# A change to a kernel

A Trainium2 kernel in Tile. Each change is traced through the code before it is run; then its result is given, and at the end why.

## The inputs

From the reference program:

~~~python
D_MODEL = 1024
BATCH = 1
SEQ = 128
DEPTH = 1
DEC_BATCH = 1
DEC_SEQ = 512
PAST_LEN = 128
GRID_W = 64
N_FOURIER_GROUPS = 4
FOURIER_GROUP_W = 128
D_FOURIER = N_FOURIER_GROUPS * FOURIER_GROUP_W
N_HEADS = 4
DK_HEAD = 128
DV_HEAD = 256
DK_TOT = N_HEADS * DK_HEAD
DV_TOT = N_HEADS * DV_HEAD
GATE_RANK = 16
GATE_TEMP = 16.0
CHUNK = 32
D_FF = 2816
N_MOD = 9
RMS_EPS = 1e-6
POS_BASE = 10000.0
IN_COLS = D_FOURIER + 2 * DK_TOT + 2 * DV_TOT + 2 * GATE_RANK + 2 * D_MODEL
kernel_name = "hybrid_fnet_gla_macaron_dit_step"
_drawn_inputs = setup_inputs
def setup_inputs(seed: int = 0) -> dict:
    key = jax.random.key(seed)
    ks = jax.random.split(key, 32)
    L, D = DEPTH, D_MODEL
    def nrm(k, shape, scale):
        return jax.random.normal(k, shape, jnp.float32) * scale
    def gain(k, shape):
        return 1.0 + 0.02 * jax.random.normal(k, shape, jnp.float32)
    st_shape = (DEC_BATCH, L, N_HEADS, DK_HEAD, DV_HEAD)
    return {
        "x_prompt": nrm(ks[0], (BATCH, SEQ, D), 1.0),
        "x_sample": nrm(ks[1], (DEC_BATCH, DEC_SEQ, D), 1.0),
        "state_gla_fwd": nrm(ks[2], st_shape, 1.0),
        "state_gla_bwd": nrm(ks[3], st_shape, 1.0),
        "c": nrm(ks[4], (DEC_BATCH, D), 1.0),
        "c_ctx": nrm(ks[5], (D,), 1.0),
        "w_ada": nrm(ks[6], (L, D, N_MOD * D), D ** -0.5),
        "b_ada": nrm(ks[7], (L, N_MOD * D), 0.02),
        "norm_ffn1": gain(ks[8], (L, D)),
        "w_ffn1_gate": nrm(ks[9], (L, D, D_FF), D ** -0.5),
        "w_ffn1_up": nrm(ks[10], (L, D, D_FF), D ** -0.5),
        "w_ffn1_down": nrm(ks[11], (L, D_FF, D), D_FF ** -0.5),
        "norm_mix": gain(ks[12], (L, D)),
        "w_in": nrm(ks[13], (L, D, IN_COLS), D ** -0.5),
        "w_alpha_fwd": nrm(ks[14], (L, GATE_RANK, DK_TOT), GATE_RANK ** -0.5),
        "b_alpha_fwd": nrm(ks[15], (L, DK_TOT), 0.1),
        "w_alpha_bwd": nrm(ks[16], (L, GATE_RANK, DK_TOT), GATE_RANK ** -0.5),
        "b_alpha_bwd": nrm(ks[17], (L, DK_TOT), 0.1),
        "gla_norm": gain(ks[18], (L, DV_TOT)),
        "w_proj_fourier": nrm(ks[19], (L, D_FOURIER, D), D_FOURIER ** -0.5),
        "w_proj_gla": nrm(ks[20], (L, DV_TOT, D), DV_TOT ** -0.5),
        "w_out": nrm(ks[21], (L, D, D), D ** -0.5),
        "norm_ffn2": gain(ks[22], (L, D)),
        "w_ffn2_gate": nrm(ks[23], (L, D, D_FF), D ** -0.5),
        "w_ffn2_up": nrm(ks[24], (L, D, D_FF), D ** -0.5),
        "w_ffn2_down": nrm(ks[25], (L, D_FF, D), D_FF ** -0.5),
        "final_norm": gain(ks[26], (D,)),
    }
def setup_inputs(seed=0):
    import zlib
    import numpy as np
    out = dict(_drawn_inputs(seed))
    spreads = {}
    factors = {'state_gla_fwd': 58.955,
     'state_gla_bwd': 49.054,
     'norm_ffn1': 6.811,
     'norm_mix': 3.625,
     'gla_norm': 34.552,
     'norm_ffn2': 20.63,
     'final_norm': 7.837,
     'b_alpha_bwd': 2.691}
    for name, (base, spread) in spreads.items():
        noise = np.random.default_rng([zlib.crc32(name.encode()), seed]).standard_normal(out[name].shape)
        drawn = base * np.exp(spread * noise) if base else spread * noise
        out[name] = __import__('jax').numpy.asarray(drawn.astype(out[name].dtype))
    for name, factor in factors.items():
        out[name] = (out[name] * factor).astype(out[name].dtype)
    return out
~~~

## The kernel

This version passes the check below. Parts that the changes do not touch are left out, as marked.

~~~python
from contextlib import ExitStack, nullcontext
import concourse.bass as bass
import concourse.tile as tile
from concourse import mybir
from concourse._compat import with_exitstack
F32 = mybir.dt.float32
F32R = mybir.dt.float32r
U32 = mybir.dt.uint32
AF = mybir.ActivationFunctionType
ALU = mybir.AluOpType
P = 128
D = 1024
KD = 8
NL = 512
NC = 128
N = NL + NC
NH = N // 2
TT = N // P
DFF = 2816
H = 4
DV = 256
EPS = 1e-6
C_F, C_Q, C_K, C_V, C_R, C_A, C_G = 0, 512, 1024, 1536, 2560, 3584, 3616
NPAGES = 26
NBLK = 10
M1, M2 = 2, 4
PARTS = (4, 6, 6, 6)
@with_exitstack
def trunk_kernel(ctx: ExitStack, tc: tile.TileContext, I, O):
    nc = tc.nc
    V, S, G, T, SP = nc.vector, nc.scalar, nc.gpsimd, nc.tensor, nc.sync
    const = ctx.enter_context(tc.tile_pool(name="const", bufs=1))
    pgs = ctx.enter_context(tc.tile_pool(name="pgs", bufs=NPAGES))
    wraw = ctx.enter_context(tc.tile_pool(name="wraw", bufs=2))
    wspl = ctx.enter_context(tc.tile_pool(name="wspl", bufs=NBLK))
    small = ctx.enter_context(tc.tile_pool(name="small", bufs=2))
    pssm = ctx.enter_context(tc.tile_pool(name="pssm", bufs=2, space=bass.MemoryType.PSUM))
    banks = ctx.enter_context(ExitStack())
    ppool = {}
    def psum(wide):
        banks.close()
        ppool.clear()
        uid[0] += 1
        for name, n in (("mm", 2), ("sc", 1)) if wide else (("pb", 6),):
            ppool[name] = banks.enter_context(tc.tile_pool(name=f"{name}{uid[0]}", bufs=n, space=bass.MemoryType.PSUM))
    dpool = ctx.enter_context(tc.tile_pool(name="dpool", bufs=1, space=bass.MemoryType.DRAM))
    uid = [0]
    psum(True)
    def pin(start):
        last = {}
        for i in nc.cur_bb.bb.instructions[start:]:
            prev = last.get(i.engine)
            if prev is not None:
                tc.add_manual_dep(i, prev, mybir.DependencyInfo(mybir.DependencyClass.NoSync,
                                                                mybir.DependencyReason.DATA), reason="pin")
            last[i.engine] = i.name
    def mark():
        return len(nc.cur_bb.bb.instructions)
    def page(dt=F32):
        uid[0] += 1
        return pgs.tile([P, 2, N], dt, tag="pg", name=f"pg{uid[0]}")
    def mm_ps():
        uid[0] += 1
        return ppool["mm"].tile([P, 2, 512], F32, tag="mm", name=f"mm{uid[0]}")
    def sc_ps():
        uid[0] += 1
        return ppool["sc"].tile([P, 2, 512], F32, tag="sc", name=f"sc{uid[0]}")
    def pb_ps():
        uid[0] += 1
        return ppool["pb"].tile([P, 512], F32, tag="pb", name=f"pb{uid[0]}")
    def out_ps():
        return [pb_ps(), pb_ps()] if "pb" in ppool else mm_ps()
    def bank(ps, hf):
        return ps[hf] if isinstance(ps, list) else ps[:, hf, :]
    def sm_ps():
        uid[0] += 1
        return pssm.tile([P, 512], F32, tag="sm", name=f"sm{uid[0]}")
    def sm_tile(shape, tag, dt=F32):
        uid[0] += 1
        return small.tile(shape, dt, tag=tag, name=f"{tag}{uid[0]}")
    def load(w, r0, nk, c0, cols):
        uid[0] += 1
        raw = wraw.tile([P, 2048], F32, tag="wraw", name=f"wraw{uid[0]}")
        v = raw[:, 0:nk * cols].rearrange("p (k c) -> p k c", k=nk)
        SP.dma_start(out=v, in_=w[r0:r0 + nk * P, c0:c0 + cols].rearrange("(k p) c -> p k c", p=P))
        return v
    def split(hi, lo, src, eng=V):
        S.activation(out=hi, in_=src, func=AF.Copy)
        eng.tensor_tensor(out=lo, in0=src, in1=hi.bitcast(F32), op=ALU.subtract)
    def block():
        uid[0] += 1
        return wspl.tile([P, 2, 512], F32R, tag="wspl", name=f"wspl{uid[0]}")
    def wsplit(src, new=block, room=512):
        nk, cols = src.shape[1], src.shape[2]
        per = room // cols
        his, los = [], []
        for k in range(0, nk, per):
            n = min(per, nk - k)
            t = new()
            hi = t[:, 0, 0:n * cols].rearrange("p (k c) -> p k c", k=n)
            lo = t[:, 1, 0:n * cols].rearrange("p (k c) -> p k c", k=n)
            split(hi, lo, src[:, k:k + n, :])
            his += [hi[:, i, :] for i in range(n)]
            los += [lo[:, i, :] for i in range(n)]
        return his, los
    def gemm_part(ps, w, acts, k, hf, nk):
        for ti, (a, b) in enumerate(((0, 0), (0, 1), (1, 0))):
            T.matmul(out=bank(ps, hf)[:, 0:NH], lhsT=w[a][k], rhs=acts[k][:, b, hf * NH:(hf + 1) * NH],
                     start=(k == 0 and ti == 0), stop=(k == nk - 1 and ti == 2))
    def gemm_w(ps, w, acts, hfs=(0, 1)):
        nk = len(acts)
        for k in range(nk):
            for ti, (a, b) in enumerate(((0, 0), (0, 1), (1, 0))):
                for hf in hfs:
                    T.matmul(out=bank(ps, hf)[:, 0:NH], lhsT=w[a][k], rhs=acts[k][:, b, hf * NH:(hf + 1) * NH],
                             start=(k == 0 and ti == 0), stop=(k == nk - 1 and ti == 2))
    def gemm_group(pss, ws, acts, hfs, hooks):
        nk = KD
        for k in range(nk):
            for ps, w in zip(pss, ws):
                for h in hfs:
                    gemm_part(ps, w, acts, k, h, nk)
            if k in hooks:
                hooks[k]()
    def ps_flat(ps):
        return ps[:, :, 0:NH]
    def halves(ap):
        return ap.rearrange("p (h n) -> p h n", h=2)
    def mm3(out, lhs, rhs, start=True, stop=True):
        T.matmul(out=out, lhsT=lhs[0], rhs=rhs[0], start=start, stop=False)
        T.matmul(out=out, lhsT=lhs[0], rhs=rhs[1], start=False, stop=False)
        T.matmul(out=out, lhsT=lhs[1], rhs=rhs[0], start=False, stop=stop)
    ident = const.tile([P, P + 1], F32, name="ident")
    SP.dma_start(out=ident, in_=I["k_id"])
# ... lines 135 to 147 left out
    vecT = const.tile([P, 128], F32, name="vecT")
    V.tensor_copy(vecT[:, 0:r], ps[:, 0:r])
    cs = const.tile([P, KD, 32], F32, name="cs")
# ... lines 151 to 153 left out
    negh = const.tile([P, 8], F32, name="negh")
    V.memset(negh, -0.5)
    eps = const.tile([P, 1], F32, name="eps")
    V.memset(eps, EPS)
    mod = const.tile([P, 9, KD, 2], F32, name="mod")
    def ada_load(i, t0=0, nt=KD):
        cols = nt * P
        kp = D // cols
        out = []
        for k0 in range(0, KD, kp):
            raw = page().rearrange("p a n -> p (a n)")[:, 0:D].rearrange("p (k c) -> p k c", k=kp)
            SP.dma_start(out=raw, in_=I["w_ada"][k0 * P:(k0 + kp) * P, i * D + t0 * P:i * D + t0 * P + cols]
                         .rearrange("(k p) c -> p k c", p=P))
            out += [raw[:, k, :] for k in range(kp)]
        return out
    def ada(i, raws, t0=0, nt=KD):
        ada_post(ada_mm(raws, nt), i, t0, nt)
    def ada_mm(raws, nt):
        ps = sm_ps()
        for k in range(KD):
            ada_step(ps, k, raws[k], nt)
        return ps
    def ada_step(ps, k, raw, nt):
        wv = raw.rearrange("p (t j c) -> p j t c", j=4, c=32)
        for j in range(4):
            T.matmul(out=ps[32 * j:32 * j + 32, 0:nt * 32].rearrange("p (t c) -> p t c", c=32),
                     lhsT=cs[:, k, :], rhs=wv[:, j], start=(k == 0), stop=(k == KD - 1), tile_position=(0, 32 * j))
    def ada_post(ps, i, t0, nt):
        tmp = sm_tile([P, KD * 32], "junk")
        V.transpose(out=tmp[:, 0:nt * 32], in_=ps[:, 0:nt * 32])
        c0 = vr["b_ada"] + i * KD + t0
        V.tensor_tensor(out=mod[:, i, t0:t0 + nt, :], in0=tmp[:, 0:nt * 32].rearrange("p (t c) -> p t c", c=32)[:, :, 0:2],
                        in1=vecT[:, c0:c0 + nt].unsqueeze(2).broadcast_to([P, nt, 2]), op=ALU.add)
    gsc = {}
    def make_gsc(stage, norm, t0=0, nt=KD):
        if stage not in gsc:
            gsc[stage] = const.tile([P, KD, 2], F32, name=f"gsc{stage}")
        c0 = vr[norm] + t0
        g = vecT[:, c0:c0 + nt].unsqueeze(2).broadcast_to([P, nt, 2])
        V.scalar_tensor_tensor(out=gsc[stage][:, t0:t0 + nt], in0=mod[:, 3 * stage + 1, t0:t0 + nt], scalar=1.0, in1=g,
                               op0=ALU.add, op1=ALU.mult)
# ... lines 195 to 199 left out
    X = [xpg[k // 2][:, k % 2, :] for k in range(KD)]
# ... lines 201 to 207 left out
    def tok_turn(t):
        ps = mm_ps().rearrange("p a (k n) -> p (a k) n", n=P)
        for k in range(KD):
            T.transpose(out=ps[:, k, :], in_=xin[t][:, k * P:(k + 1) * P], identity=ident)
        return ps
# ... lines 213 to 229 left out
    def tok_fold(t):
        sq = xin[t].rearrange("p (k n) -> p k n", k=KD)
        if t == 4:
            V.tensor_tensor(out=sq[:, 0:4], in0=sq[:, 0:4], in1=sq[:, 4:8], op=ALU.add)
        V.tensor_tensor(out=sq[:, 0:2], in0=sq[:, 0:2], in1=sq[:, 2:4], op=ALU.add)
        V.tensor_tensor(out=sq[:, 0], in0=sq[:, 0], in1=sq[:, 1], op=ALU.add)
    def tok_stats(ts):
        n = len(ts)
        ps = sm_ps()
        for i, t in enumerate(ts):
            sq = xin[t].rearrange("p (k n) -> p k n", k=KD)
            T.matmul(out=ps[:, i:i + 1], lhsT=sq[:, 0, :], rhs=ones1, start=True, stop=True)
        ms = sm_tile([P, 8], "ms")
        S.activation(out=ms[:, 0:n], in_=ps[:, 0:n], func=AF.Identity, scale=1.0 / D, bias=eps)
        rs = sm_tile([P, 8], "rs")
        G.tensor_tensor(out=rs[:, 0:n], in0=ms[:, 0:n], in1=negh[:, 0:n], op=ALU.pow)
        return rs
    def tok_widen(rs, n):
        rb = sm_tile([P, N], "g")[:, 0:n * P].rearrange("p (t c) -> p t c", t=n)
        V.tensor_copy(rb, rs[:, 0:n].unsqueeze(2).broadcast_to([P, n, P]))
        return rb
    def tok_spread(rb, n, dst):
        ps = sm_ps()
        for i in range(n):
            T.matmul(out=ps[:, i * P:(i + 1) * P], lhsT=rb[:, i, :], rhs=ident, start=True, stop=True)
        S.activation(out=dst, in_=ps[:, 0:n * P], func=AF.Copy)
    GB = 64
    NG = NH // GB
    HSEG = (((0, 0, NH),), ((0, NH, NL), (1, NL, N)))
    class Norm:
        def __init__(self, stage, full=False):
            self.stage, self.F = stage, [] if full else None
            self.acc = page()
            self.hs = []
            self.rs = [None, None]
        def add(self, X, k, hf):
            a, b = hf * NH, (hf + 1) * NH
            if k == 0:
                S.activation(out=self.acc[:, 0, a:b], in_=X[k][:, a:b], func=AF.Square)
            else:
                sq = sm_tile([P, NH], "sqh")
                S.activation(out=sq, in_=X[k][:, a:b], func=AF.Square)
                V.tensor_tensor(out=self.acc[:, 0, a:b], in0=self.acc[:, 0, a:b], in1=sq, op=ALU.add)
        def stats(self, hf):
            a = hf * NH
            ps = sm_ps()
            for g in range(NG):
                T.matmul(out=ps[0:GB, g:g + 1], lhsT=self.acc[:, 0, a + g * GB:a + (g + 1) * GB], rhs=ones1,
                         start=True, stop=True)
            ms = sm_tile([P, 8], "ms")
            V.tensor_scalar(out=ms[0:GB, 0:NG], in0=ps[0:GB, 0:NG], scalar1=1.0 / D, scalar2=EPS,
                            op0=ALU.mult, op1=ALU.add)
            self.rs[hf] = sm_tile([P, 8], "rs")
            G.tensor_tensor(out=self.rs[hf][0:GB, 0:NG], in0=ms[0:GB, 0:NG], in1=negh[0:GB, 0:NG], op=ALU.pow)
        def spread(self, hf):
            rb = sm_tile([P, N], "t")[0:GB, 0:NG * P].rearrange("p (g c) -> p g c", g=NG)
            V.tensor_copy(rb, self.rs[hf][0:GB, 0:NG].unsqueeze(2).broadcast_to([GB, NG, P]))
            self.R = sm_ps()
            for g in range(NG):
                T.matmul(out=self.R[:, g * GB:(g + 1) * GB], lhsT=rb[:, g, :], rhs=ident[0:GB, 0:GB], start=True, stop=True)
        def apply(self, X, hf, ks=range(KD)):
            g, sh = gsc[self.stage], mod[:, 3 * self.stage]
            for k in ks:
                if len(self.hs) <= k:
                    self.hs.append(page(F32R))
                    if self.F is not None and k < KD // 2:
                        self.F.append(page())
                h = self.hs[k]
                t = sm_tile([P, NH], "hn")
                for r, a, b in HSEG[hf]:
                    o = a - hf * NH
                    V.scalar_tensor_tensor(out=t[:, o:o + b - a], in0=X[k][:, a:b], scalar=g[:, k, r:r + 1],
                                           in1=self.R[:, o:o + b - a], op0=ALU.mult, op1=ALU.mult)
                    S.activation(out=h[:, 0, a:b], in_=t[:, o:o + b - a], func=AF.Identity, bias=sh[:, k, r:r + 1])
                if self.F is not None:
                    f = self.F[k % (KD // 2)][:, k // (KD // 2), :]
                    for r, a, b in HSEG[hf]:
                        o = a - hf * NH
                        S.activation(out=f[:, a:b], in_=t[:, o:o + b - a], func=AF.Identity, bias=sh[:, k, r:r + 1])
                for r, a, b in HSEG[hf]:
                    o = a - hf * NH
                    V.scalar_tensor_tensor(out=h[:, 1, a:b], in0=t[:, o:o + b - a], scalar=sh[:, k, r:r + 1],
                                           in1=h[:, 0, a:b].bitcast(F32), op0=ALU.add, op1=ALU.subtract)
    def add_gated(ps, gate, X, k, hf):
        for r, a, b in HSEG[hf]:
            o = a - hf * NH
            V.scalar_tensor_tensor(out=X[k][:, a:b], in0=bank(ps, hf)[:, o:o + b - a], scalar=gate[:, k, r:r + 1],
                                   in1=X[k][:, a:b], op0=ALU.mult, op1=ALU.add)
    def halved(wd, r0, acts, gate, X, each, mid, cut=NH):
        nk = len(acts)
        late = []
        def flush():
            while late:
                late.pop(0)()
        for hf, c0, c1 in ((0, 0, cut), (1, cut, N)):
            for mp in range(4):
                rd = load(wd, r0, nk, mp * 256, 256)
                for m in range(2):
                    k = 2 * mp + m
                    w = wsplit(rd[:, :, m * P:(m + 1) * P])
                    ps = pb_ps() if "pb" in ppool else mm_ps()[:, hf, :]
                    for i in range(nk):
                        for ti, (a, b) in enumerate(((0, 0), (0, 1), (1, 0))):
                            T.matmul(out=ps[:, 0:c1 - c0], lhsT=w[a][i], rhs=acts[i][:, b, c0:c1],
                                     start=(i == 0 and ti == 0), stop=(i == nk - 1 and ti == 2))
                    flush()
                    for r, a, b in ((0, c0, min(c1, NL)), (1, NL, c1)):
                        if a < b:
                            V.scalar_tensor_tensor(out=X[k][:, a:b], in0=ps[:, a - c0:b - c0], scalar=gate[:, k, r:r + 1],
                                                   in1=X[k][:, a:b], op0=ALU.mult, op1=ALU.add)
                    late.append(lambda k=k, hf=hf: each(k, hf))
                    if hf == 1 and k in mid:
                        late.append(mid[k])
        flush()
    def even(h):
        return h[:, :, 0:NH]
    def odd(h):
        return h[:, :, NH:N]
    class Act7:
        def __init__(self, hs, F):
            n = len(hs) // 2
            pt = [page(F32R) for _ in range(n)]
            p4 = [page(F32R) for _ in range((n + 1) // 2)]
            self.b11 = [even(h) for h in hs[:n]]
            self.b21 = [even(h) for h in hs[n:]]
            self.b22 = [odd(h) for h in hs[n:]]
            self.t1 = [odd(h) for h in hs[:n]]
            self.t2 = [even(p) for p in pt]
            self.t3 = [odd(p) for p in pt]
            self.t4 = [(even, odd)[k % 2](p4[k // 2]) for k in range(n)]
            self.n = n
            self.f = [[F[k + i * n][:, c:c + NH] for i in range(2) for c in (0, NH)] for k in range(n)]
        def each(self, step):
            for k in range(self.n):
                step(k)
        def sum13(self, k, eng=G):
            f11, f12, f21, f22 = self.f[k]
            G.tensor_tensor(out=f11, in0=f12, in1=f11, op=ALU.subtract)
            eng.tensor_tensor(out=f12, in0=f22, in1=f12, op=ALU.subtract)
        def sum2(self, k):
            f11, f12, f21, f22 = self.f[k]
            V.tensor_tensor(out=f22, in0=f22, in1=f11, op=ALU.subtract)
        def sum4(self, k, eng=G):
            f11, f12, f21, f22 = self.f[k]
            eng.tensor_tensor(out=f21, in0=f21, in1=f22, op=ALU.subtract)
        def put1(self, k, eng=V):
            split(self.t1[k][:, 0, :], self.t1[k][:, 1, :], self.f[k][0], eng)
        def put2(self, k, eng=V):
            split(self.t2[k][:, 0, :], self.t2[k][:, 1, :], self.f[k][3], eng)
        def put3(self, k, eng=V):
            split(self.t3[k][:, 0, :], self.t3[k][:, 1, :], self.f[k][1], eng)
        def put4(self, k, eng=V):
            split(self.t4[k][:, 0, :], self.t4[k][:, 1, :], self.f[k][2], eng)
    def paired(pages):
        return [p[:, i, :] for i in range(2) for p in pages]
    class Pair7:
        def __init__(self, raw, act, take):
            n = self.n = raw.shape[1] // 2
            self.a11, self.a12, self.a21, self.a22 = [raw[:, k:k + n, c:c + P] for c in (0, P) for k in (0, n)]
            self.act, self.take = act, take
            self.w, self.p, self.s = {}, {}, set()
        def block(self):
            n = self.n
            return block()[:, :, 0:n * P].rearrange("p s (k c) -> p s k c", k=n)
        def sum(self, i):
            if i in self.s:
                return
            self.s.add(i)
            if i == 7:
                self.weights(1)
                G.tensor_tensor(out=self.a11, in0=self.a11, in1=self.a21, op=ALU.subtract)
            if i == 5:
                self.sum(7)
                G.tensor_tensor(out=self.a21, in0=self.a21, in1=self.a22, op=ALU.add)
            if i == 6:
                self.sum(5)
                self.weights(4)
                G.tensor_tensor(out=self.a22, in0=self.a22, in1=self.a11, op=ALU.subtract)
            if i == 3:
                self.sum(6)
                self.weights(2)
                G.tensor_tensor(out=self.a12, in0=self.a12, in1=self.a22, op=ALU.subtract)
        def weights(self, i):
            if i in self.w:
                return
            self.sum(i)
            self.w[i] = self.block()
            src = {1: self.a11, 2: self.a12, 3: self.a12, 4: self.a22, 5: self.a21, 6: self.a22, 7: self.a11}[i]
            split(self.w[i][:, 0], self.w[i][:, 1], src)
        def product(self, i):
            self.weights(i)
            a = self.act
            x = {1: a.b11, 2: a.b21, 3: a.b22, 4: a.t4, 5: a.t1, 6: a.t2, 7: a.t3}[i]
            self.p[i] = pb_ps()[:, 0:NH]
            for k in range(self.n):
                for ti, (s, t) in enumerate(((0, 0), (0, 1), (1, 0))):
                    T.matmul(out=self.p[i], lhsT=self.w[i][:, s, k, :], rhs=x[k][:, t, :], start=(k == 0 and ti == 0),
                             stop=(k == self.n - 1 and ti == 2))
        def begin(self):
            self.product(1)
            self.product(2)
            self.take.c11(self.p[1], self.p[2])
        def end(self):
            self.product(7)
            self.product(4)
            self.product(6)
            self.take.uv(self.p[6], self.p[7])
            self.take.c21(self.p[4])
            self.product(5)
            self.take.c22(self.p[5])
            self.product(3)
            self.take.c12(self.p[3])
        def run(self):
            self.begin()
            self.end()
    class Take:
        def c11(self, p1, p2):
            self.x0, self.x1 = self.out()
            self.u, self.v = [sm_tile([P, NH], t) for t in ("hn", "sqh")]
            S.activation(out=self.u, in_=p1, func=AF.Copy)
            V.tensor_tensor(out=self.x0[:, 0:NH], in0=self.u, in1=p2, op=ALU.add)
        def uv(self, p6, p7):
            V.tensor_tensor(out=self.u, in0=self.u, in1=p6, op=ALU.add)
            self.mixed = V.tensor_tensor(out=self.v, in0=self.u, in1=p7, op=ALU.add)
        def c21(self, p4):
            V.tensor_tensor(out=self.x1[:, 0:NH], in0=self.v, in1=p4, op=ALU.add)
        def c22(self, p5):
            V.tensor_tensor(out=self.x1[:, NH:N], in0=self.v, in1=p5, op=ALU.add)
            V.tensor_tensor(out=self.u, in0=self.u, in1=p5, op=ALU.add)
            self.done(1)
        def c12(self, p3):
            self.last = V.tensor_tensor(out=self.x0[:, NH:N], in0=self.u, in1=p3, op=ALU.add)
            self.done(0)
        def out(self):
            return [sm_tile([P, N], self.tag) for _ in range(2)]
    class TakeGate(Take):
        tag = "g"
        def done(self, i):
            x = self.x1 if i else self.x0
            S.activation(out=x, in_=x, func=AF.Silu)
    class TakeUp(Take):
        tag = "t"
        def __init__(self, gate, hid):
            self.g, self.hid, self.h = gate, hid, [None, None]
        def done(self, i):
            x, g = (self.x1, self.g.x1) if i else (self.x0, self.g.x0)
            G.tensor_tensor(out=x, in0=x, in1=g, op=ALU.mult)
            self.h[i] = page(F32R)
            split(self.h[i][:, 0, :], self.h[i][:, 1, :], x)
            if i == 0:
                self.hid += self.h
    def ffn(hs, F, wg, wu, wd, gate, X, entry, each, mid, parts, fill=lambda: None, first=None, cut=NH):
        def swiglu(pg, pu):
            g = sm_tile([P, N], "g")
            t = sm_tile([P, N], "t")
            for hf in range(2):
                c = slice(hf * NH, (hf + 1) * NH)
                S.activation(out=g[:, c], in_=bank(pg, hf)[:, 0:NH], func=AF.Silu)
                V.tensor_tensor(out=t[:, c], in0=bank(pu, hf)[:, 0:NH], in1=g[:, c], op=ALU.mult)
            return t
        def keep(t, hid):
            h = page(F32R)
            split(h[:, 0, :], h[:, 1, :], t)
            hid.append(h)
        f0 = 0
        late = []
        def down(f0, nf, hid, take):
            per = KD // nf * 2
            for m in range(KD):
                if m % per == 0:
                    rd = load(wd, f0 * P, nf, m * P, per * P)
                with tc.issue_after((take.mixed if m < M2 else take.last).ins) if m >= M1 else nullcontext():
                    w = wsplit(rd[:, :, m % per * P:(m % per + 1) * P])
                pd = out_ps()
                gemm_w(pd, w, hid)
                for hf in range(2):
                    add_gated(pd, gate, X, m, hf)
        for nf in parts:
            hid = []
            for f in range(f0, f0 + nf, 2):
                if f == 0:
                    w = first
                    if w is None:
                        rg = load(wg, 0, KD, 0, 256)
                        ru = load(wu, 0, KD, 0, 256)
                        w = [wsplit(raw[:, :, i * P:(i + 1) * P]) for i in range(2) for raw in (rg, ru)]
                    p = [out_ps() for _ in range(3)]
                    entry(p, w)
                    m1 = mark()
                    act = Act7(hs, paired(F))
                    tg = TakeGate()
                    pair = Pair7(load(wg, 0, KD, 2 * P, 256), act, tg)
                    act.each(act.sum13)
                    t = swiglu(p[0], p[1])
                    pair.weights(1)
                    pair.weights(2)
                    act.each(act.put3)
                    keep(t, hid)
                    pu = out_ps()
                    gemm_w(pu, w[3], hs)
                    act.each(act.sum2)
                    pair.sum(5)
                    act.each(act.sum4)
                    pair.weights(7)
                    act.each(act.put4)
                    pair.weights(4)
                    t = swiglu(p[2], pu)
                    act.each(act.put2)
                    pair.begin()
                    pair.weights(6)
                    keep(t, hid)
                    act.each(act.put1)
                    pair.weights(5)
                    pin(m1)
                    fill()
                else:
                    if pair:
                        pair.end()
                        pair = None
                    else:
                        tg = TakeGate()
                        Pair7(load(wg, 0, KD, f * P, 256), act, tg).run()
                    fill()
                    if late:
                        late.pop()(tg)
                    Pair7(load(wu, 0, KD, f * P, 256), act, TakeUp(tg, hid)).run()
                    fill()
            if f0 + nf == DFF // P:
                halved(wd, f0 * P, hid, gate, X, each, mid, cut)
                break
            late.append(lambda take, f0=f0, nf=nf, hid=hid: down(f0, nf, hid, take))
            f0 += nf
    Rsb = page()
    LAG = (3, 1)
    chunks = ((0, 2), (2, 2), (4, 4))
    raws = [[ada_load(i, *chunks[0]) for i in (1, 0)]]
    strips = [load(I[w], 0, KD, 0, 256) for w in ("w_ffn1_gate", "w_ffn1_up")]
    raws += [[ada_load(i, *ch) for i in (1, 0)] for ch in chunks[1:]]
    hs1, F1 = [], []
    def chunk_mod(ci):
        ada(1, raws[ci][0], *chunks[ci])
        make_gsc(0, "norm_ffn1", *chunks[ci])
        ada(0, raws[ci][1], *chunks[ci])
    def chunk_apply(ks):
        for k in ks:
            h = page(F32R)
            t = sm_tile([P, N], "t")
            for r, a, b in ((0, 0, NL), (1, NL, N)):
                sh = mod[:, 0, k, r:r + 1]
                V.scalar_tensor_tensor(out=t[:, a:b], in0=X[k][:, a:b], scalar=gsc[0][:, k, r:r + 1], in1=Rsb[:, 0, a:b],
                                       op0=ALU.mult, op1=ALU.mult)
                S.activation(out=h[:, 0, a:b], in_=t[:, a:b], func=AF.Identity, bias=sh)
            if k < KD // 2:
                F1.append(page())
            f = F1[k % (KD // 2)][:, k // (KD // 2), :]
            for r, a, b in ((0, 0, NL), (1, NL, N)):
                S.activation(out=f[:, a:b], in_=t[:, a:b], func=AF.Identity, bias=mod[:, 0, k, r:r + 1])
            for r, a, b in ((0, 0, NL), (1, NL, N)):
                V.scalar_tensor_tensor(out=h[:, 1, a:b], in0=t[:, a:b], scalar=mod[:, 0, k, r:r + 1],
                                       in1=h[:, 0, a:b].bitcast(F32), op0=ALU.add, op1=ALU.subtract)
            hs1.append(h)
    m0 = mark()
    turned = [tok_turn(0)]
    first = [None] * 4
    def strip_split(i):
        f, m = ((0, 0), (1, 0), (0, 1), (1, 1))[i]
        first[i] = wsplit(strips[f][:, :, m * P:(m + 1) * P])
    m0 = mark()
    for t in range(TT):
        if t + 1 < TT:
            turned.append(tok_turn(t + 1))
        tok_load(t, turned[t])
        if t >= 1:
# ... lines 603 to 605 left out
    for j in range(4):
        S.activation(out=xpg[j][:, :, NL:N], in_=turned[4][:, 2 * j:2 * j + 2, :], func=AF.Copy)
    ada_post(aps[0], 1, *chunks[0])
    aps.append(ada_mm(raws[0][1], 2))
    tok_fold(4)
    rsB = tok_stats((3, 4))
# ... lines 612 to 622 left out
    strip_split(3)
    psum(False)
    def group1(p, _):
        def a(ci, i):
            ada(i, raws[ci][1 - i], *chunks[ci])
            if i == 1:
                make_gsc(0, "norm_ffn1", *chunks[ci])
            else:
                chunk_apply(range(chunks[ci][0], sum(chunks[ci])))
        def g(k):
            for ps, w in zip(p, first):
                for hf in range(2):
                    gemm_part(ps, w, hs1, k, hf, KD)
# ... lines 636 to 642 left out
    hg = [const.tile([P, KD, 2], F32, name=f"hg{i}") for i in range(2)]
    def half_gate(t, i):
        V.tensor_scalar(out=t, in0=mod[:, i], scalar1=0.5, scalar2=None, op0=ALU.mult)
    def ada_stream(order):
        for i in order:
            ps = sm_ps()
            for k in range(KD):
                raw = page().rearrange("p a n -> p (a n)")[:, 0:D]
                SP.dma_start(out=raw, in_=I["w_ada"][k * P:(k + 1) * P, i * D:(i + 1) * D])
                ada_step(ps, k, raw, KD)
                if k == KD - 1:
                    ada_post(ps, i, 0, KD)
# ... lines 655 to 665 left out
    def ada_fill():
        for _ in range(quota.pop(0) if quota else 0):
            next(stream, None)
    nm2 = Norm(1)
    def norm_hooks(nm, X, hf, k1, k2):
        def f1():
            nm.stats(hf)
        def f2():
            nm.spread(hf)
            nm.apply(X, hf)
        return {k1: f1, k2: f2}
# ... lines 677 to 697 left out
        V.tensor_tensor(out=wal[b - 16:b, :], in0=walr[b - 16:b, :], in1=wal[b - 16:b, :].bitcast(F32), op=ALU.subtract)
    def tok_weights(c0, n, new=block, room=512):
        his, los = [], []
        for k0 in (0, 4):
            h, l = wsplit(load(w_in, k0 * P, 4, c0, n), new, room)
            his += h
            los += l
        return his, los
    def tok_gemm(ps_out, w, t):
        for k in range(KD):
            for ti, (a, b) in enumerate(((0, 0), (0, 1), (1, 0))):
                T.matmul(out=ps_out, lhsT=h2[k][:, a, t * P:(t + 1) * P], rhs=w[b][k],
                         start=(k == 0 and ti == 0), stop=(k == KD - 1 and ti == 2))
    def tok_page():
        return page().rearrange("p a n -> p (a n)").rearrange("p (t c) -> p t c", t=TT)
    def gate_r(dst, src, hd):
        S.activation(out=dst, in_=src, func=AF.Silu)
        g = glan[:, hd * DV:(hd + 1) * DV].unsqueeze(1).broadcast_to([P, dst.shape[1], DV])
        V.tensor_tensor(out=dst, in0=dst, in1=g, op=ALU.mult)
    def proj_tok(w, n, each, ts):
        per = 512 // n
# ... lines 719 to 730 left out
    def qk_weights(hd):
        return [wsplit(load(w_in, 0, KD, c0 + hd * P, P)) for c0 in (C_Q, C_K)]
    def qk_out(pss):
        qk = page()
        for i, ps in enumerate(pss):
            S.activation(out=halves(qk[:, i, :]), in_=ps_flat(ps), func=AF.Copy, scale=QS if i == 0 else 1.0)
        return qk
    def proj_qk(hd):
        pss = []
        for w in qk_weights(hd):
            pss.append(mm_ps())
            gemm_w(pss[-1], w, h2)
        return qk_out(pss)
    def proj_v(hd):
        vt = tok_page()
        proj_tok(tok_weights(C_V + hd * DV, DV), DV,
                 lambda t, m, ps: V.tensor_copy(vt[:, t:t + m, :], ps), range(TT))
        return vt
    def proj_r(hd):
        gt = tok_page()
        proj_tok(tok_weights(C_R + hd * DV, DV), DV, lambda t, m, ps: gate_r(gt[:, t:t + m, :], ps, hd), range(TT))
        return gt
    QS = 2.0 * float(P) ** -0.5
    HL = H - 1
# ... lines 755 to 758 left out
    def r_alr(t, m, ps):
        src = ps[:, :, DV:DV + 32].rearrange("p t (d c) -> p t d c", d=2)
        dst = [alr_d[:, t:t + m, :, 16 * i:16 * i + 16] for i in range(3)]
        S.activation(out=dst[0].bitcast(F32R), in_=src, func=AF.Copy)
        V.tensor_tensor(out=dst[1].bitcast(F32R), in0=src, in1=dst[0], op=ALU.subtract)
        V.tensor_copy(dst[2], dst[0])
        gate_r(g_last[:, t:t + m, :], ps[:, :, 0:DV], HL)
# ... lines 766 to 769 left out
    xd = dpool.tile([P, KD, N], F32, name="xd")
# ... lines 771 to 783 left out
    od = dpool.tile([P, KD, N], F32, name="od")
    def head(hd, qk, before):
        q2, kk = qk[:, 0, :], qk[:, 1, :]
        tot = page()
        t1 = page()
        t2 = page()
# ... lines 790 to 803 left out
        V.tensor_tensor(out=t1, in0=t1, in1=t2, op=ALU.subtract)
        S.activation(out=tot, in_=t1, func=AF.Exp, scale=1.0 / 16.0)
        R = page()
        L = page()
        V.scalar_tensor_tensor(out=R[:, 0, :], in0=q2, scalar=0.5, in1=tot[:, 0, :], op0=ALU.mult, op1=ALU.mult)
        V.scalar_tensor_tensor(out=L[:, 1, :], in0=q2, scalar=0.5, in1=tot[:, 1, :], op0=ALU.mult, op1=ALU.mult)
# ... lines 810 to 812 left out
        PT = pt2[:, 0, :]
# ... lines 814 to 819 left out
        V.tensor_tensor(out=PTc, in0=scf.rearrange("p (c i) -> p c i", c=TT),
                        in1=eye.unsqueeze(1).broadcast_to([P, TT, P]), op=ALU.mult)
# ... lines 822 to 826 left out
        def side(ap, h, i):
            return ap.rearrange("p (b s i) -> p b s i", s=2, i=h)[:, :, i, :]
# ... lines 829 to 857 left out
        for dr, src, cs_ in ((0, L[:, 0, :], (0, 1, 2, 4)), (1, R[:, 1, :], (1, 2, 3, 4))):
# ... lines 859 to 890 left out
        V.tensor_scalar(out=ms[:, 0:TT], in0=ssq[:, 0:TT], scalar1=1.0 / DV, scalar2=EPS, op0=ALU.mult, op1=ALU.add)
        rs = sm_tile([P, 8], "rs")
        G.tensor_tensor(out=rs[:, 0:TT], in0=ms[:, 0:TT], in1=negh[:, 0:TT], op=ALU.pow)
# ... lines 894 to 896 left out
        def turn():
            for e in range(2):
                o = sm_tile([P, N], "t")
                ps = out_ps()
                for c in range(TT):
                    T.transpose(out=bank(ps, c // 4)[:, c % 4 * P:(c % 4 + 1) * P], in_=op[:, c, e * P:(e + 1) * P],
                                identity=ident)
                for i, (a, b) in enumerate(((0, NL), (NL, N))):
                    S.activation(out=o[:, a:b], in_=bank(ps, i)[:, 0:b - a], func=AF.Copy)
                SP.dma_start(out=od[:, 2 * hd + e, :], in_=o)
# ... lines 907 to 913 left out
    gbd = [dpool.tile([P, KD, N], F32, name=f"gbd{i}") for i in range(2)]
    def plain(raw, acts, done):
        for m in range(2):
            w = wsplit(raw[:, :, m * P:(m + 1) * P])
            ps = out_ps()
            gemm_w(ps, w, acts)
            done(m, ps)
    class TakeBranch(Take):
        tag = "g"
        def __init__(self, i, mp):
            self.i, self.mp = i, mp
        def done(self, m):
            g = self.x1 if m else self.x0
            S.activation(out=g, in_=g, func=AF.Sigmoid)
            SP.dma_start(out=gbd[self.i][:, 2 * self.mp + m, :], in_=g)
# ... lines 929 to 936 left out
    raw = load(w_in, 0, KD, C_G + D, 256)
# ... lines 938 to 941 left out
    def first_gate(m):
        g = sm_tile([P, N], "g")
        for hf in range(2):
            S.activation(out=g[:, hf * NH:(hf + 1) * NH], in_=bank(ps[m], hf)[:, 0:NH], func=AF.Sigmoid)
        SP.dma_start(out=gbd[1][:, m, :], in_=g)
# ... lines 947 to 967 left out
    for mp in range(2, 4):
# ... lines 969 to 971 left out
        raw = page()
# ... lines 973 to 978 left out
    class TakeF(Take):
        def out(self):
            self.fp = page()
            return [self.fp[:, i, :] for i in range(2)]
        def done(self, m):
            pass
    fs = []
# ... lines 986 to 990 left out
    for mp in range(4):
# ... lines 992 to 995 left out
        V.tensor_tensor(out=fe[:, 1:256], in0=f[:, 1:256], in1=f[:, 511:256:-1], op=ALU.add)
        V.memset(fo[:, 0:1], 0.0)
        V.tensor_tensor(out=fo[:, 1:256], in0=f[:, 1:256], in1=f[:, 511:256:-1], op=ALU.subtract)
# ... lines 999 to 1035 left out
    def load_ga(k):
        g = sm_tile([P, N], "t")
        SP.dma_start(out=g, in_=gbd[0][:, k, :])
        return g
# ... lines 1040 to 1050 left out
    for mp in range(4):
        def proj(m, ps):
            k = 2 * mp + m
            g = ga.pop(k) if k in ga else load_ga(k)
            for hf in range(2):
                c = slice(hf * NH, (hf + 1) * NH)
                V.tensor_tensor(out=ya[k][:, c], in0=bank(ps, hf)[:, 0:NH], in1=g[:, c], op=ALU.mult)
        plain(load(I["w_proj_fourier"], 0, 4, mp * 256, 256), mT, proj)
        if mp == 0:
            act.each(act.sum2)
            act.each(act.sum4)
        act.each(getattr(act, f"put{(3, 4, 2, 1)[mp]}"))
    yin = [None] * KD
    class TakeY(Take):
        tag = "t"
        def __init__(self, mp):
            self.k = 2 * mp
        def out(self):
            self.g = []
            for i in range(2):
                self.g.append(sm_tile([P, N], "g"))
                SP.dma_start(out=self.g[i], in_=gbd[1][:, self.k + i, :])
                yin[self.k + i] = page(F32R)
            return Take.out(self)
        def half(self, i, hf):
            c = slice(hf * NH, (hf + 1) * NH)
            x, y = (self.x0, self.x1)[i][:, c], yin[self.k + i]
            V.tensor_tensor(out=x, in0=x, in1=self.g[i][:, c], op=ALU.mult)
            V.tensor_tensor(out=x, in0=x, in1=ya[self.k + i][:, c], op=ALU.add)
            split(y[:, 0, c], y[:, 1, c], x)
        def done(self, i):
            self.half(i, 0)
            self.half(i, 1)
    for mp in range(4):
        Pair7(load(I["w_proj_gla"], 0, KD, mp * 256, 256), act, TakeY(mp)).run()
    xpg = [page() for _ in range(4)]
    X = [xpg[k // 2][:, k % 2, :] for k in range(KD)]
    for j in range(4):
        SP.dma_start(out=xpg[j], in_=xd[:, 2 * j:2 * j + 2, :])
    nm3 = Norm(2, True)
    halved(I["w_out"], 0, yin, mod[:, 5], X, lambda k, hf: nm3.add(X, k, hf), norm_hooks(nm3, X, 0, 0, 1))
    fng = page().rearrange("p a n -> p (a n)")[:, 0:D]
# ... lines 1093 to 1096 left out
    for hf, g in enumerate(groups):
        Y.append([page().rearrange("p a n -> p (a n)")[:, 0:D] for _ in g])
        fss.append(const.tile([P, len(g), KD], F32, name=f"fss{hf}"))
    def each2(k, hf):
        ps = [pb_ps(), pb_ps()]
        for i, t in enumerate(groups[hf]):
            T.transpose(out=ps[i % 2][:, i // 2 * P:(i // 2 + 1) * P], in_=X[k][:, t * P:(t + 1) * P], identity=ident)
        for i, t in enumerate(groups[hf]):
            src = ps[i % 2][:, i // 2 * P:(i // 2 + 1) * P]
            junk = sm_tile([P, KD * 32], "junk")
            S.activation(out=junk[:, 0:P], in_=src, func=AF.Square, accum_out=fss[hf][:, i, k:k + 1])
        for i, t in reversed(list(enumerate(groups[hf]))):
            src = ps[i % 2][:, i // 2 * P:(i // 2 + 1) * P]
            V.tensor_tensor(out=Y[hf][i][:, k * P:(k + 1) * P], in0=src, in1=fng[:, k * P:(k + 1) * P], op=ALU.mult)
    def after3(hf):
        n = len(groups[hf])
        ms = sm_tile([P, 8], "ms")
        V.tensor_reduce(out=ms[:, 0:n], in_=fss[hf], op=ALU.add, axis=mybir.AxisListType.X)
        V.tensor_scalar(out=ms[:, 0:n], in0=ms[:, 0:n], scalar1=1.0 / D, scalar2=EPS, op0=ALU.mult, op1=ALU.add)
        rs = sm_tile([P, 8], "rs")
        G.tensor_tensor(out=rs[:, 0:n], in0=ms[:, 0:n], in1=negh[:, 0:n], op=ALU.pow)
        for i, t in enumerate(groups[hf]):
            y = Y[hf][i]
            V.tensor_scalar(out=y[:, 0:640], in0=y[:, 0:640], scalar1=rs[:, i:i + 1], scalar2=None, op0=ALU.mult)
            S.activation(out=y[:, 640:D], in_=y[:, 640:D], func=AF.Copy, scale=rs[:, i:i + 1])
            SP.dma_start(out=O[1][0, t * P:(t + 1) * P, :] if t < 4 else O[0][0, :, :], in_=y)
    def group2(p, w):
        gemm_group(p, w[0:3], nm3.hs, (0,), norm_hooks(nm3, X, 1, 2, 5))
        gemm_group(p, w[0:3], nm3.hs, (1,), {})
    ffn(nm3.hs, nm3.F, I["w_ffn2_gate"], I["w_ffn2_up"], I["w_ffn2_down"], hg[1], X,
        group2, each2, {2: lambda: after3(0)}, PARTS, cut=cut)
    after3(1)
_INS = ["x_prompt", "x_sample", "state_gla_fwd", "state_gla_bwd", "c", "c_ctx", "w_ada", "b_ada", "norm_ffn1",
# ... lines 1130 to 1132 left out
_LAYERED = {"w_ada", "w_ffn1_gate", "w_ffn1_up", "w_ffn1_down", "w_in", "w_alpha_fwd", "w_alpha_bwd",
            "w_proj_fourier", "w_proj_gla", "w_out", "w_ffn2_gate", "w_ffn2_up", "w_ffn2_down"}
_VECS = ["c", "c_ctx", "b_ada", "norm_ffn1", "norm_mix", "norm_ffn2", "b_alpha_fwd", "b_alpha_bwd"]
_OUTS = [((1, 128, 1024), "float32"), ((1, 512, 1024), "float32"),
         ((1, 1, 4, 128, 256), "float32"), ((1, 1, 4, 128, 256), "float32")]
def _shape_constants():
    import numpy as np
    j = np.arange(P)[:, None]
    i = np.arange(P)[None, :]
    kid = np.zeros((P, P + 1), np.float32)
    kid[:, 0:P] = np.eye(P)
    kid[:, P] = 1.0
    msk = np.zeros((P, 8, P), np.float32)
    msk[:, 0] = np.eye(P)
    for l in range(7):
        h = 1 << l
        msk[:, l + 1] = (i // (2 * h) == j // (2 * h)) & (i // h != j // h)
    nf = D // 4
    omega = (np.float32(10000.0) ** (-np.arange(nf, dtype=np.float32) / np.float32(nf))).astype(np.float32)
    ra = np.arange(8, dtype=np.float32)[None, :] * omega[:, None]
    ca = np.arange(64, dtype=np.float32)[None, :] * omega[:, None]
    prow = np.concatenate([np.sin(ra), np.cos(ra)], 0).astype(np.float32).reshape(4, P, 8).transpose(1, 0, 2)
    pcol = np.concatenate([np.sin(ca), np.cos(ca)], 0).astype(np.float32).reshape(4, P, 64).transpose(1, 0, 2)
    pos = np.concatenate([prow.reshape(P, -1), pcol.reshape(P, -1)], 1)
    t = np.arange(256)[:, None]
    u = np.arange(512)[None, :]
    ang = 2.0 * np.pi * ((t * u) % 512) / 512.0
    cos = np.cos(ang) / np.sqrt(512.0)
    sin = -np.sin(ang) / np.sqrt(512.0)
    sin[0] = (1.0 - 2.0 * (np.arange(512) % 2)) / np.sqrt(512.0)
    dft = np.concatenate([cos, sin], 0).astype(np.float32)
    a = 2.0 * np.pi * ((i * j) % P) / P
    chn = np.concatenate([np.cos(a), np.sin(a), np.cos(a), -np.sin(a)], 0) / np.sqrt(128.0)
    dft = np.ascontiguousarray(np.concatenate([dft, chn.astype(np.float32)], 1))
    return {"k_id": kid, "k_msk": msk, "k_pos": np.ascontiguousarray(pos), "k_dft": dft}
def kernel(**inputs):
    import numpy as _np
    import concourse.bacc as _bacc
    import concourse.tile as _tile
    from concourse import mybir as _mybir
    from concourse.bass_utils import run_bass_kernel_spmd as _run
    nc = _bacc.Bacc("TRN2", target_bir_lowering=False, num_devices=1)
    arrays, ins, outs = {}, {}, []
    host = {}
    for name in _INS:
        a = _np.asarray(inputs[name])
        host[name] = _np.ascontiguousarray(a[0] if name in _LAYERED else a)
    host["k_vecs"] = _np.concatenate([host.pop(n).reshape(-1, P) for n in _VECS])
    host.update(_shape_constants())
    for name, a in host.items():
        arrays[f"in_{name}_dram"] = a
        ins[name] = nc.dram_tensor(f"in_{name}_dram", a.shape, _mybir.dt.from_np(a.dtype), kind="ExternalInput").ap()
    for i, (shape, dtype) in enumerate(_OUTS):
        dt = _mybir.dt.from_np(_np.dtype(dtype))
        outs.append(nc.dram_tensor(f"out_{i}_dram", shape, dt, kind="ExternalOutput").ap())
    with _tile.TileContext(nc) as tc:
        trunk_kernel(tc, ins, outs)
    r = _run(nc, [arrays], core_ids=[0])
    return tuple(r.results[0][f"out_{i}_dram"] for i in range(len(_OUTS)))
~~~

## The check

Each version is built for the chip and then run in the instruction-level simulator with its race detector on. The run must end, and the outputs must be finite and agree with the reference within bounds. A version can fail by a data race, a semaphore race, a deadlock, NaN or inf, wrong values, a read of memory that it has not written, or a refusal by the build. The simulator fills memory that was never written with NaN and refuses most reads of bytes that still belong to an earlier tile. Tile gives a tile its slot at its first write; tiles of one tag take their slots in the order in which the code first writes them, while other ready work may be reordered; a deadlock over slots is found when the kernel is built. The race detector takes semaphore waits and drains, with what follows from them, as order. Queue order serves between TensorE's matmuls and transposes, except in the row-tile case below; on another engine it does not order a compute instruction's write after an earlier compute instruction's read, whatever the distance. It also counts as data races, when nothing orders them, two engines on one PSUM bank and 32-partition quadrant, reads included; two matmuls from different row tiles of one tiling mode into one bank and quadrant; and two Pool instructions in which different Q7 cores both read or both write the same 16 partitions, the cores being counted from each operand's start partition. A wait on an engine's compute instruction covers its earlier compute instructions. Most reads of SBUF or PSUM bytes last written under another tensor's name are refused, padding included.

## Change 1, to the kernel above

~~~diff
--- before.py
+++ after.py
@@ -21,10 +21,10 @@
 DV = 256
 EPS = 1e-6
 C_F, C_Q, C_K, C_V, C_R, C_A, C_G = 0, 512, 1024, 1536, 2560, 3584, 3616
-NPAGES = 26
-NBLK = 10
+NPAGES = 30
+NBLK = 9
 M1, M2 = 2, 4
-PARTS = (4, 6, 6, 6)
+PARTS = (6, 6, 6, 4)
 @with_exitstack
 def trunk_kernel(ctx: ExitStack, tc: tile.TileContext, I, O):
     nc = tc.nc
@@ -383,9 +383,10 @@
     def paired(pages):
         return [p[:, i, :] for i in range(2) for p in pages]
     class Pair7:
-        def __init__(self, raw, act, take):
+        def __init__(self, raw, act, take, alternate=False):
             n = self.n = raw.shape[1] // 2
-            self.a11, self.a12, self.a21, self.a22 = [raw[:, k:k + n, c:c + P] for c in (0, P) for k in (0, n)]
+            ks = (slice(0, 2 * n, 2), slice(1, 2 * n, 2)) if alternate else (slice(0, n), slice(n, 2 * n))
+            self.a11, self.a12, self.a21, self.a22 = [raw[:, k, c:c + P] for c in (0, P) for k in ks]
             self.act, self.take = act, take
             self.w, self.p, self.s = {}, {}, set()
         def block(self):
@@ -467,17 +468,63 @@
         def done(self, i):
             x = self.x1 if i else self.x0
             S.activation(out=x, in_=x, func=AF.Silu)
+    class Hidden7:
+        def __init__(self):
+            self.b11, self.b21, self.b22, self.t1, self.t2, self.t3, self.t4 = [[] for _ in range(7)]
+            self.p4 = None
+        def put(self, where, dst, src):
+            split(dst[:, 0, :], dst[:, 1, :], src)
+            where.append(dst)
+        def second(self, x1):
+            self.h1 = page(F32R)
+            self.put(self.b21, even(self.h1), x1[:, 0:NH])
+            self.put(self.b22, odd(self.h1), x1[:, NH:N])
+        def first(self, x0, x1):
+            h0, pt = page(F32R), page(F32R)
+            f11, f12, f21, f22 = x0[:, 0:NH], x0[:, NH:N], x1[:, 0:NH], x1[:, NH:N]
+            self.put(self.b11, even(h0), f11)
+            G.tensor_tensor(out=f11, in0=f12, in1=f11, op=ALU.subtract)
+            G.tensor_tensor(out=f12, in0=f22, in1=f12, op=ALU.subtract)
+            self.put(self.t1, odd(h0), f11)
+            G.tensor_tensor(out=f22, in0=f22, in1=f11, op=ALU.subtract)
+            self.put(self.t3, odd(pt), f12)
+            G.tensor_tensor(out=f21, in0=f21, in1=f22, op=ALU.subtract)
+            self.put(self.t2, even(pt), f22)
+            if self.p4 is None:
+                self.p4 = page(F32R)
+                self.put(self.t4, even(self.p4), f21)
+            else:
+                self.put(self.t4, odd(self.p4), f21)
+                self.p4 = None
+    class HiddenPlain(list):
+        def one(self, x):
+            h = page(F32R)
+            split(h[:, 0, :], h[:, 1, :], x)
+            return h
+        def second(self, x1):
+            self.h1 = self.one(x1)
+        def first(self, x0, x1):
+            self += [self.one(x0), self.h1]
     class TakeUp(Take):
         tag = "t"
         def __init__(self, gate, hid):
-            self.g, self.hid, self.h = gate, hid, [None, None]
+            self.g, self.hid = gate, hid
         def done(self, i):
             x, g = (self.x1, self.g.x1) if i else (self.x0, self.g.x0)
             G.tensor_tensor(out=x, in0=x, in1=g, op=ALU.mult)
-            self.h[i] = page(F32R)
-            split(self.h[i][:, 0, :], self.h[i][:, 1, :], x)
-            if i == 0:
-                self.hid += self.h
+            if i:
+                self.hid.second(x)
+            else:
+                self.hid.first(x, self.x1)
+    class TakeDown(Take):
+        tag = "t"
+        def __init__(self, mp, gate, X):
+            self.mp, self.gate, self.X = mp, gate, X
+        def done(self, i):
+            k, x = 2 * self.mp + i, self.x1 if i else self.x0
+            for r, a, b in ((0, 0, NL), (1, NL, N)):
+                V.scalar_tensor_tensor(out=self.X[k][:, a:b], in0=x[:, a:b], scalar=self.gate[:, k, r:r + 1],
+                                       in1=self.X[k][:, a:b], op0=ALU.mult, op1=ALU.add)
     def ffn(hs, F, wg, wu, wd, gate, X, entry, each, mid, parts, fill=lambda: None, first=None, cut=NH):
         def swiglu(pg, pu):
             g = sm_tile([P, N], "g")
@@ -487,25 +534,13 @@
                 S.activation(out=g[:, c], in_=bank(pg, hf)[:, 0:NH], func=AF.Silu)
                 V.tensor_tensor(out=t[:, c], in0=bank(pu, hf)[:, 0:NH], in1=g[:, c], op=ALU.mult)
             return t
-        def keep(t, hid):
-            h = page(F32R)
-            split(h[:, 0, :], h[:, 1, :], t)
-            hid.append(h)
         f0 = 0
         late = []
         def down(f0, nf, hid, take):
-            per = KD // nf * 2
-            for m in range(KD):
-                if m % per == 0:
-                    rd = load(wd, f0 * P, nf, m * P, per * P)
-                with tc.issue_after((take.mixed if m < M2 else take.last).ins) if m >= M1 else nullcontext():
-                    w = wsplit(rd[:, :, m % per * P:(m % per + 1) * P])
-                pd = out_ps()
-                gemm_w(pd, w, hid)
-                for hf in range(2):
-                    add_gated(pd, gate, X, m, hf)
+            for mp in range(KD // 2):
+                Pair7(load(wd, f0 * P, nf, mp * 256, 256), hid, TakeDown(mp, gate, X), True).run()
         for nf in parts:
-            hid = []
+            hid = HiddenPlain() if f0 + nf == DFF // P else Hidden7()
             for f in range(f0, f0 + nf, 2):
                 if f == 0:
                     w = first
@@ -520,11 +555,10 @@
                     tg = TakeGate()
                     pair = Pair7(load(wg, 0, KD, 2 * P, 256), act, tg)
                     act.each(act.sum13)
-                    t = swiglu(p[0], p[1])
+                    t0 = swiglu(p[0], p[1])
                     pair.weights(1)
                     pair.weights(2)
                     act.each(act.put3)
-                    keep(t, hid)
                     pu = out_ps()
                     gemm_w(pu, w[3], hs)
                     act.each(act.sum2)
@@ -533,12 +567,13 @@
                     pair.weights(7)
                     act.each(act.put4)
                     pair.weights(4)
-                    t = swiglu(p[2], pu)
+                    t1 = swiglu(p[2], pu)
                     act.each(act.put2)
                     pair.begin()
                     pair.weights(6)
-                    keep(t, hid)
+                    hid.second(t1)
                     act.each(act.put1)
+                    hid.first(t0, t1)
                     pair.weights(5)
                     pin(m1)
                     fill()
@@ -1171,7 +1206,7 @@
     import concourse.tile as _tile
     from concourse import mybir as _mybir
     from concourse.bass_utils import run_bass_kernel_spmd as _run
-    nc = _bacc.Bacc("TRN2", target_bir_lowering=False, num_devices=1)
+    nc = _bacc.Bacc("TRN2", target_bir_lowering=False, num_devices=1, dynamic_dma_scratch_size=1024)
     arrays, ins, outs = {}, {}, []
     host = {}
     for name in _INS:
~~~

### Trace

1. The diff in order.
   - Constants: `NPAGES` 26 to 30, `NBLK` 10 to 9, `PARTS` (4,6,6,6) to (6,6,6,4). These touch tags `pg` and `wspl`.
   - `Pair7.__init__` gains `alternate`, which picks the k rows of `raw` with step 2.
   - New `Hidden7` and `HiddenPlain` make the hidden operands from tag `pg`. `TakeUp` hands its results to them.
   - New `TakeDown` takes two `t` tiles and adds into `X`.
   - `down` becomes four `Pair7` runs. `keep` and the `issue_after` edges go.
   - At f == 0, `t0` and `t1` both live until `hid.first`.
   - The build call gains `dynamic_dma_scratch_size=1024`.

2. Space, in bytes per partition.
   - A page is 2·640·4 = 5120, so 30 take 153600. `wspl` takes 9·4096 = 36864 and `wraw` 2·8192 = 16384.
   - The printed `small` tags (junk 1024, ms 32, rs 32, g 2560, t 2560, hn 1280, sqh 1280) give 8768, doubled 17536. Sum: 224384.
   - The Trainium skill's SBUF page gives 224 KiB active with a 16 KiB descriptor scratch taken out. With scratch 1024 the limit is about 228,200, leaving about 3,800.
   - Printed constants: ident 516, vecT 512, cs 1024, negh 32, eps 4, mod 576, gsc 192, hg 128, fss at most about 192. With padding this is near 3232, so about 600 remain for tiles in omitted lines.
   - The old version left about 212,800 − 208000, about 4,800, so the new margin is 1024 tighter. The omitted constants cannot be seen. No printed line overflows.

3. Does anything need the descriptor scratch? Every printed DMA is `SP.dma_start`. The DMA page places software-generated rings in that carveout only for GpSimd-issued DMAs, and none is printed.

4. Row pairing in `down`.
   - For nf = 6, `load(wd, f0*P, 6, mp*256, 256)` uses 1536 of 2048 columns.
   - `slice(0,6,2)` gives rows 0, 2, 4 and `slice(1,6,2)` gives 1, 3, 5. So a11 is even rows at column 0, a12 odd rows at column 0, and a21/a22 the same at column 128.
   - `Hidden7` gets one x0 (even f) and one x1 (odd f) per pair, in order f0, f0+2, f0+4. Index k of `b11` therefore meets row 2k, and `b21` row 2k+1.
   - `block()[:, :, 0:384]` fits in 512 columns. Stepped slices keep dim 0 as partitions, legal for ScalarE, VectorE and GpSimd.

5. Do the hidden sums match the algorithm of `Act7`?
   - `Act7`: f11 = f12−f11, f12 = f22−f12, f22 = f22−f11, f21 = f21−f22; t1 = f11, t3 = f12, t2 = f22, t4 = f21.
   - `first` issues these four in that order and puts the same results, with b11 split before f11 is overwritten.
   - `second` splits x1 into b21 and b22 before `first` changes f22 or f21, since `done(1)` in `c22` precedes `done(0)` in `c12`.
   - The split reads on S and V, then the G writes, are WAR pairs on one tile, which Tile orders.
   - All Pool operands start at partition 0, so each Q7 core keeps to its own 16 partitions. The formulas agree.

6. Is every byte written before it is read? `even(h0)` and `odd(h0)` hold b11 and t1; `pt` holds t2 and t3; `h1` holds b21 and b22. With three pairs, the first `p4` is filled even then odd, and the second has only its even half written; `t4[2]` is that even half. `product` reads only listed views, so the unwritten odd half is never touched.

7. Pages in a full part.
   - One `Hidden7` of three pairs takes 3·3 + 2 = 11.
   - In ffn2, X 4, hs 8 (the odd halves of the first four hold t1) and act pages 4+2 make 18; `fng`, also from the pool, makes 19. 19 + 11 = 30, exactly the pool.
   - Is an old `hid` held while a new one fills? At f = 6, `late.pop()(tg)` runs `down` before `Pair7(... TakeUp)` writes any new hidden page. The earlier matmuls free the 11 without needing the new ones.
   - `acc` and F are done by then, and `Y` is first written in `each2`, during the last `halved`.
   - In ffn1, 18 + 11 = 29, leaving one page for the `w_ada` streaming. Each raw page is released by its own `ada_step`, so one rotates. `ada_stream` is partly omitted; its printed loop holds no more.
   - The last part holds 4 plain pages, against which halved's new pages fit.

8. First strip and the pinned region.
   - Pages: X 4, hs 8, F 4, act 6, hid 4 (h1, h0, pt, p4), plus fng: 27.
   - Tag `t`: t0 and t1 fill both slots until `hid.first`; the next `t` writer is a later `Take`, after them in code order.
   - Tag `g`: the two swiglu tiles are finished before `pair.begin` writes x0.
   - `pin(m1)` keeps program order per engine. `hid.second`, `put1`, `hid.first`, `weights(5)` on S and V wait only on earlier work.

9. Blocks with 9 slots. The four strips take 8; `weights(1)` takes the ninth. `weights(2)` waits for strips 0 to 2, whose matmuls are in `entry`, earlier. Afterwards w[3] 2 plus products 1, 2, 7, 4, 6, 5 make at most 8. A `Pair7` takes 7, while `halved` for nf = 4 takes one block per wsplit. Printed projections take 4. The omitted weight prefetch around `proj_tok` is not visible.

10. PSUM and temporaries in `down`. Each product is one `pb` tile of 320 columns, six banks in all. p1 and p2 are drained by `c11`; p7, p4, p6 then p5, p3 follow, five at most before reads. `hn` and `sqh` are released at `c12` and `c22`. tg's two `g` tiles stay untouched, since `TakeDown` uses `t`. Its two `t` tiles finish in `done`, before the next run's. Each product starts with `start=True` in its own bank.

11. `TakeDown` adds segments 0..512 and 512..640 with `gate[:, k, 0]` and `gate[:, k, 1]`, as `HSEG` covered. X indices 2·mp+i run 0 to 7, once per part. The V operands are SBUF with matching start partitions. The removed `issue_after` edges were NoSync ordering only; data waits remain with Tile.

12. The last part: 6+6+6+4 = 22 = DFF/P, so `HiddenPlain` serves `halved`. `self += [...]` extends the list in place: h0, h1, h2, h3, in f order. `len(acts)` is 4 and `load` uses 1024 columns.

13. Rounding. Down now adds one level of seven-product sums in fp32 with hi/lo splits, as gate and up already do. The errors grow by a small factor; no cancellation beyond that is introduced.

14. Weighing: no certain fault was found. The riskiest access is the 11-page hidden set against a pool filled to exactly 30, closed by `late.pop()(tg)` standing before the `TakeUp` run. Possible residual failures are a refusal for space (about 600 bytes for unseen tiles) and a slot deadlock in omitted code. The forecast is a pass.

Verdict before the run: it passes the check (chance of passing: 77 in 100).

### Result

The version passed the check. It also gave the right result on a Trainium2 chip.

## Why change 1 passed

A near version deadlocked:

~~~text
DeadlockException: Deadlock detected!
Tile pg1844_12853 (needed by I-12854, InstActivation from kernel.py::88) is waiting for a slot of tag 'pg' of pool 'pgs' (bufs=29); all of that tag's slots are held by pg1611_11211, pg1612_11212, pg1613_11213, pg1614_11214, pg1668_11629, pg1671_11636, pg1674_11643, pg1677_11650, pg1680_11657, pg1682_11663, pg1684_11669, pg1686_11675, pg1711_11870, pg1746_12147, pg1747_12148, pg1748_12149, pg1749_12150, pg1750_12151, pg1751_12152, pg1770_12307, pg1771_12320, pg1772_12321, pg1773_12334, pg1798_12530, pg1801_12554, pg1802_12555, pg1839_12815, pg1842_12839, pg1843_12840.
[cut]
~~~

From that version to this one:

~~~diff
--- before.py
+++ after.py
@@ -22,6 +22,6 @@
 EPS = 1e-6
 C_F, C_Q, C_K, C_V, C_R, C_A, C_G = 0, 512, 1024, 1536, 2560, 3584, 3616
-NPAGES = 29
-NBLK = 10
+NPAGES = 30
+NBLK = 9
 M1, M2 = 2, 4
 PARTS = (6, 6, 6, 4)
~~~

The first of the tightest places is the second FFN's first part, where three pairs fill one `Hidden7`. Each pair needs `h1`, `h0` and `pt`, and two `p4` pages serve the three, so the set is 11. Beside it live 4 pages of `X`, 8 of `hs`, `fng` and the 6 of `Act7`: 19 + 11 = 30. `NPAGES = 30` holds exactly that.

The near version has 29, and its message lists holders that fit the code: four consecutive ids from pg1611, eight from pg1668 to pg1686, pg1711, six from pg1746, then hidden groups of 4, 3 and 3. The thirtieth, pg1844, follows pg1843 and is awaited by an `InstActivation`, likely the `split` inside `self.put(self.t4, even(self.p4), f21)` of the third pair. The hidden pages are freed only by `down`, which `late.pop()(tg)` starts in the next part and whose products also read the page that is waiting, so no slot can come back.

`NBLK = 9` pays for most of the page: 5120 bytes added, 4096 returned. The deciding rule, a wait while all slots of a tag are held, comes from the message; the counts come from the code.

The trace in hindsight. The forecast was right. Step 7 decided it: 18 pages plus `fng` is 19, and 11 more is "exactly the pool"; the message's 29 holders plus one waiter confirm the 30. Step 14 credits `late.pop()(tg)`; that guards the second part, while in the first part `NPAGES = 30` alone does. Steps 2 (omitted constants), 7 (`ada_stream`) and 9 (prefetch around `proj_tok`) rested on left-out lines. The result settles their doubts: space sufficed, no slot deadlock occurred, and nine blocks were enough. On step 13, the pass shows only that the errors stayed within the check's bounds; the factor by which they grew was not measured.

To carry over. When a change makes operands outlive a loop until a delayed consumer, count the tag's simultaneous pages at the last write before that consumer, including long-lived pages and half-filled ones, and compare with `bufs`.
